# A change to a kernel

A Trainium2 kernel in Tile for eight cores. Each change is traced through the code before it is run; then its result is given, and at the end why.

## The reference

~~~python
import jax
import jax.numpy as jnp
from jax import lax
import numpy as np
D_MODEL = 1024
BATCH = 1
SEQ = 512
DEPTH = 2
CHUNK = 64
N_META = 16
N_HEADS_A = 8
HEAD_DIM = 64
D_A = N_HEADS_A * HEAD_DIM
N_IDX_HEADS = 8
IDX_DIM = HEAD_DIM
TOPK_MAX = 256
POOL_WINDOWS = (2, 4, 8, 16)
N_POOL_GROUPS = len(POOL_WINDOWS)
D_B = D_MODEL // 2
POOL_GROUP_DIM = D_B // N_POOL_GROUPS
Q_BLOCK = 128
ROPE_THETA = 10000.0
EPS = 1e-6
NEG_INF = -1e30
IN_WIDTHS = (D_A, HEAD_DIM, HEAD_DIM, D_A, D_B, D_B, N_IDX_HEADS * IDX_DIM, IDX_DIM, N_IDX_HEADS, 2 * D_MODEL)
D_IN = sum(IN_WIDTHS)
kernel_name = 'hybrid_dsa_pool_gated_block'
def rms_norm(x, g):
    xf = x.astype(jnp.float32)
    y = xf * lax.rsqrt(jnp.mean(xf * xf, axis=-1, keepdims=True) + EPS)
    return (y * g.astype(jnp.float32)).astype(x.dtype)
def rope_tables(length, dim):
    inv_freq = 1.0 / (ROPE_THETA ** (jnp.arange(0, dim, 2, dtype=jnp.float32) / dim))
    ang = jnp.arange(length, dtype=jnp.float32)[:, None] * inv_freq[None, :]
    ang = jnp.concatenate([ang, ang], axis=-1)
    return jnp.cos(ang), jnp.sin(ang)
def apply_rope(x, cos, sin):
    half = x.shape[-1] // 2
    xf = x.astype(jnp.float32)
    rot = jnp.concatenate([-xf[..., half:], xf[..., :half]], axis=-1)
    return (xf * cos + rot * sin).astype(x.dtype)
def chunk_id(pos):
    return jnp.where(pos < N_META, 0, 1 + (pos - N_META) // CHUNK)
def indexer_sparse_attention(q, k, v, q_idx, k_idx, w_idx, k_top):
    B, T = q.shape[0], q.shape[1]
    n_blk = -(-T // Q_BLOCK)
    t_pad = n_blk * Q_BLOCK
    def to_blocks(a):
        a = jnp.pad(a, [(0, 0), (0, t_pad - T)] + [(0, 0)] * (a.ndim - 2))
        return jnp.moveaxis(a.reshape((B, n_blk, Q_BLOCK) + a.shape[2:]), 1, 0)
    key_chunk = chunk_id(jnp.arange(T))
    query_chunk = chunk_id(jnp.arange(t_pad)).reshape(n_blk, Q_BLOCK)
    k_idx_f = k_idx.astype(jnp.float32)
    idx_scale = (N_IDX_HEADS ** -0.5) * (IDX_DIM ** -0.5)
    attn_scale = HEAD_DIM ** -0.5
    gather = jax.vmap(lambda table, ids: table[ids])
    def one_block(args):
        qb, qib, wib, qcb = args
        s = jnp.einsum('bqhd,bkd->bqhk', qib.astype(jnp.float32), k_idx_f)
        score = jnp.einsum('bqhk,bqh->bqk', jax.nn.relu(s), wib.astype(jnp.float32) * idx_scale)
        visible = key_chunk[None, :] <= qcb[:, None]
        score = jnp.where(visible[None], score, NEG_INF)
        _, sel = lax.top_k(score, k_top)
        valid = key_chunk[sel] <= qcb[None, :, None]
        kg = gather(k, sel)
        vg = gather(v, sel)
        logits = jnp.einsum('bqhd,bqkd->bqhk', qb, kg).astype(jnp.float32) * attn_scale
        logits = jnp.where(valid[:, :, None, :], logits, NEG_INF)
        p = jax.nn.softmax(logits, axis=-1).astype(vg.dtype)
        return jnp.einsum('bqhk,bqkd->bqhd', p, vg)
    out = lax.map(one_block, (to_blocks(q), to_blocks(q_idx), to_blocks(w_idx), query_chunk))
    return jnp.moveaxis(out, 0, 1).reshape(B, t_pad, N_HEADS_A, HEAD_DIM)[:, :T]
def multiscale_pool(u, pool_w, pool_b, pool_s):
    B, T, C = u.shape
    G = POOL_GROUP_DIM
    uf = u.astype(jnp.float32)
    cs = jnp.concatenate([jnp.zeros((B, 1, C), jnp.float32), jnp.cumsum(uf, axis=1)], axis=1)
    t1 = jnp.arange(1, T + 1, dtype=jnp.float32)
    means = []
    for g, w in enumerate(POOL_WINDOWS):
        csg = cs[..., g * G:(g + 1) * G]
        lag = jnp.concatenate([jnp.zeros((B, w, G), jnp.float32), csg[:, :T + 1 - w]], axis=1)
        cnt = jnp.minimum(t1, float(w))
        means.append((csg[:, 1:] - lag[:, 1:]) / cnt[None, :, None])
    pooled = (jnp.concatenate(means, axis=-1) - uf).astype(u.dtype).reshape(B, T, N_POOL_GROUPS, G)
    mixed = jnp.einsum('btgc,gcd->btgd', pooled, pool_w) + pool_b.reshape(N_POOL_GROUPS, G)
    return mixed.reshape(B, T, C) * pool_s
def hybrid_layer(x, norm_g, w_in, qn_g, kn_g, pool_w, pool_b, pool_s, w_a, w_b, w_out, cos, sin, k_top):
    B, T, _ = x.shape
    h = rms_norm(x, norm_g)
    proj = jnp.einsum('btd,de->bte', h, w_in)
    q, k, v, gate_a, u_b, gate_b, q_idx, k_idx, w_idx, merge = jnp.split(
        proj, np.cumsum(IN_WIDTHS)[:-1].tolist(), axis=-1)
    cos_h, sin_h = cos[:, None, :], sin[:, None, :]
    q = apply_rope(rms_norm(q.reshape(B, T, N_HEADS_A, HEAD_DIM), qn_g), cos_h, sin_h)
    k = apply_rope(rms_norm(k, kn_g), cos, sin)
    q_idx = apply_rope(q_idx.reshape(B, T, N_IDX_HEADS, IDX_DIM), cos_h, sin_h)
    k_idx = apply_rope(k_idx, cos, sin)
    attn = indexer_sparse_attention(q, k, v, q_idx, k_idx, w_idx, k_top).reshape(B, T, D_A)
    y_a = jnp.einsum('bte,ed->btd', attn * jax.nn.silu(gate_a), w_a)
    pooled = multiscale_pool(u_b, pool_w, pool_b, pool_s)
    y_b = jnp.einsum('bte,ed->btd', pooled * jax.nn.silu(gate_b), w_b)
    g_a, g_b = jnp.split(jax.nn.sigmoid(merge), 2, axis=-1)
    return x + jnp.einsum('btd,de->bte', g_a * y_a + g_b * y_b, w_out)
def setup_float32(seed: int = 0) -> dict:
    key = jax.random.key(0)
    ks = jax.random.split(key, 12)
    def nrm(k, shape, scale):
        return scale * jax.random.normal(k, shape, jnp.float32)
    return {
        'x': nrm(ks[0], (BATCH, SEQ, D_MODEL), 1.0),
        'meta_tokens': nrm(ks[1], (N_META, D_MODEL), 1.0),
        'norm_gain': 1.0 + nrm(ks[2], (DEPTH, D_MODEL), 0.05),
        'w_in': nrm(ks[3], (DEPTH, D_MODEL, D_IN), D_MODEL ** -0.5),
        'q_norm_gain': 1.0 + nrm(ks[4], (DEPTH, HEAD_DIM), 0.05),
        'k_norm_gain': 1.0 + nrm(ks[5], (DEPTH, HEAD_DIM), 0.05),
        'pool_w': nrm(ks[6], (DEPTH, N_POOL_GROUPS, POOL_GROUP_DIM, POOL_GROUP_DIM), POOL_GROUP_DIM ** -0.5),
        'pool_b': nrm(ks[7], (DEPTH, D_B), 0.02),
        'pool_scale': 1.0 + nrm(ks[8], (DEPTH, D_B), 0.1),
        'w_branch_a': nrm(ks[9], (DEPTH, D_A, D_MODEL), D_A ** -0.5),
        'w_branch_b': nrm(ks[10], (DEPTH, D_B, D_MODEL), D_B ** -0.5),
        'w_out': nrm(ks[11], (DEPTH, D_MODEL, D_MODEL), D_MODEL ** -0.5),
    }
def reference_float32(x, meta_tokens, norm_gain, w_in, q_norm_gain, k_norm_gain, pool_w, pool_b, pool_scale,
              w_branch_a, w_branch_b, w_out):
    B, S, _ = x.shape
    k_top = min(TOPK_MAX, S // 4)
    meta = jnp.broadcast_to(meta_tokens.astype(x.dtype)[None], (B, N_META, D_MODEL))
    h = jnp.concatenate([meta, x], axis=1)
    T = S + N_META
    cos, sin = rope_tables(T, HEAD_DIM)
    for l in range(DEPTH):
        h = hybrid_layer(h, norm_gain[l], w_in[l], q_norm_gain[l], k_norm_gain[l], pool_w[l], pool_b[l],
                         pool_scale[l], w_branch_a[l], w_branch_b[l], w_out[l], cos, sin, k_top)
    return h[:, N_META:]
_drawn_inputs = setup_float32
def setup_float32(seed=0):
    import zlib
    import numpy as np
    out = dict(_drawn_inputs(seed))
    spreads = {}
    factors = {'q_norm_gain': 8.0, 'k_norm_gain': 8.0, 'pool_b': 6.016}
    for name, (base, spread) in spreads.items():
        noise = np.random.default_rng([zlib.crc32(name.encode()), seed]).standard_normal(out[name].shape)
        drawn = base * np.exp(spread * noise) if base else spread * noise
        out[name] = jnp.asarray(drawn.astype(out[name].dtype))
    for name, factor in factors.items():
        out[name] = (out[name] * factor).astype(out[name].dtype)
    return out
def setup_inputs():
    return {k: jnp.asarray(v).astype(jnp.bfloat16) for k, v in setup_float32(0).items()}
def reference(**inputs):
    out = reference_float32(**{k: v.astype(jnp.float32) for k, v in inputs.items()})
    return jax.tree.map(lambda v: v.astype(jnp.bfloat16), out)
~~~

## The kernel

This version passes the check below. Parts that the changes do not touch are left out, as marked.

~~~python
import ml_dtypes
import numpy as np
from concourse import mybir
import concourse.bass as bass
from concourse.dve_ops import TENSOR_TENSOR_REDUCE_ADD_MIN
BF = mybir.dt.bfloat16
F16 = mybir.dt.float16
F32 = mybir.dt.float32
F32R = mybir.dt.float32r
A = mybir.AluOpType
AF = mybir.ActivationFunctionType
GROUPS = [list(range(8))]
NT = 80
EPS = 1e-6
NR = 11
def input_shard_spec():
    return {"x": (None, ("core_a", "core_b", "hbm"), None)}
def _core_tables():
    inv = (1.0 / (np.float32(10000.0) ** (np.arange(0, 64, 2, dtype=np.float32) / np.float32(64)))).astype(np.float32)
    tab = np.zeros((8, 128, 160 + 264 + 1), np.float32)
    for c in range(8):
        pos = np.concatenate([16 + 64 * c + np.arange(64), np.arange(16)]).astype(np.float32)
# ... lines 23 to 50 left out
def _pool_table():
    inv = np.zeros((4, 16), np.float32)
    for g, w in enumerate((2, 4, 8, 16)):
        inv[g] = w / np.minimum(np.arange(1, 17), w)
    return np.broadcast_to(inv.reshape(1, 64), (128, 64)).astype(np.float32)
def kernel(tc, ins, outs):
# ... lines 57 to 71 left out
    ):
        V, S, P, T = nc.vector, nc.scalar, nc.gpsimd, nc.tensor
        w_in = ins["w_in"]
        def pj(shape, dt=F32):
            return ppj.tile(shape, dt, name="pj", tag="pj")
        def lg(shape):
            return plg.tile(shape, F32, name="lg", tag="lg")
        xr = cst.tile([NT, 1024], BF, name="xr")
        nc.sync.dma_start(out=xr[0:64, :], in_=ins["x"][0])
        gb = cst.tile([128, 768], BF, name="gb")
        S.dma_start(out=gb[:], in_=gtab[:, :])
        nc.sync.dma_start(out=xr[64:80, :], in_=ins["meta_tokens"][:, :])
        sv0 = cst.tile([16, 128], BF, name="sv0")
        S.dma_start(out=sv0[:], in_=ins["norm_gain"].rearrange("l (k p) -> (l k) p", p=128))
        sg4 = cst.tile([4, 64], BF, name="sg4")
        def wsrc(l, a, b):
            return w_in[l].rearrange("(k p) n -> p k n", p=128)[:, :, a if b is None else slice(a, b)]
        W = [dict(), dict()]
        def load_w(l, key, gated=True):
            d = W[l]
            def dma(o, i):
                if gated:
                    P.memset(o[0:1, 0, 0:1], 0.0)
                nc.sync.dma_start(out=o, in_=i)
            if key == "I":
                t = wp.tile([128, 8, 584], BF, name="WI")
                dma(t[:, 0:4, :], wsrc(l, 2176, 2760)[:, 0:4, :])
                dma(t[:, 4:8, :], wsrc(l, 2176, 2760)[:, 4:8, :])
            elif key == "Q":
                t = wp.tile([128, 8, 640], BF, name="WQ")
                dma(t[:, :, 512:640], wsrc(l, 512, 640))
                dma(t[:, :, 0:512], wsrc(l, 0, 512))
            elif key == "U":
                t = wp.tile([128, 8, 512], BF, name="WU")
                dma(t[:], wsrc(l, 1152, 1664))
            elif key == "G":
                t = wp.tile([128, 8, 384], BF, name="WG")
                dma(t[:, :, 0:128], wsrc(l, bass.ds(pid_sp * 128 + (pid_sp >> 2) * 512 + 640, 128), None))
                dma(t[:, :, 128:384], wsrc(l, bass.ds(pid_sp * 256 + 2760, 256), None))
            elif key == "A":
                t = wp.tile([128, 4, 1024], BF, name="WA")
                dma(t[:], ins["w_branch_a"][l].rearrange("(k p) n -> p k n", p=128))
            elif key == "B":
                t = wp.tile([128, 4, 1024], BF, name="WB")
                dma(t[:], ins["w_branch_b"][l].rearrange("(k p) n -> p k n", p=128))
            elif key == "O":
                t = wp.tile([128, 8, 1024], BF, name="WO")
# ... lines 119 to 123 left out
        ct = cst.tile([128, 425], F32, name="ct")
# ... lines 125 to 128 left out
        pw = cst.tile([128, 8, 128], BF, name="pw")
        ps2 = cst.tile([128, 2], BF, name="ps2")
        psc = cst.tile([128, 2], F32, name="psc")
        pb4 = cst.tile([4, 2, 128], BF, name="pb4")
        pws = cst.tile([128, 8, 128], F16, name="pws")
        pbs = cst.tile([4, 2, 128], F16, name="pbs")
        ind = cst.tile([4, 4, NT], F16, name="ind")
        invt = cst.tile([128, 64], F32, name="invt")
        onesr = cst.tile([128, 128], F32R, name="onesr")
        V.memset(onesr[:].bitcast(F32), 1.0 / 1024.0)
        blkr = cst.tile([128, 128], F32R, name="blkr")
# ... lines 140 to 142 left out
        ones1 = cst.tile([128, 1], F32, name="ones1")
        V.memset(ones1[:], 1.0)
        neg = cst.tile([128, 1], F32, name="neg")
        V.memset(neg[:], -1.0)
        mm = cst.tile([128, 16 * NR - 126], F32, name="mm")
        V.memset(mm[:], -1e29)
        epsc = cst.tile([128, 2], F32, name="epsc")
        V.memset(epsc[:, 0:1], EPS)
        V.memset(epsc[:, 1:2], float(np.log(0.125)))
        zer = cst.tile([128, 512], BF, name="zer")
        V.memset(zer[:], 0.0)
        def pe_busy(n):
            t = lg([128, 512])
            for _ in range(n):
                T.matmul(t[:], lhsT=zer[:, 0:128], rhs=zer[:], start=True, stop=True)
        pe_busy(7)
        def pe_fill(n):
            t = pj([128, 512])
            for _ in range(n):
                T.matmul(t[:], lhsT=zer[:, 0:128], rhs=zer[:], start=True, stop=True)
        QI = cst.tile([128, 4, 2, 64], F16, name="QI")
        U = cst.tile([128, 4, 112], F32, name="U")
        P.memset(U[:], 0.0)
        send = wk.tile([128, 128], F32, name="send")
        P.memset(send[64:128, 64:96], 0.0)
        idb, sel = gb[:, 0:128], (gb[:, 128:256], gb[:, 640:768])
        gf = cst.tile([128, 640], F32, name="gf")
# ... lines 170 to 173 left out
        id16 = cst.tile([128, 128], F16, name="id16")
        vec = cst.tile([128, 40], F32, name="vec")
        ps = pj([128, 16], BF)
# ... lines 177 to 179 left out
        for hf in range(2):
# ... lines 181 to 185 left out
        xT = wk2.tile([128, 8, NT], F32, name="xT")
        g4 = cst.tile([64, 4], F32, name="g4")
        def small_vectors(step):
            if step == 1:
                ps = pj([128, 2, 4])
                T.matmul(ps[:, 0, :], lhsT=dup, rhs=g4[:], start=True, stop=True)
                T.matmul(ps[:, 1, :], lhsT=swd, rhs=g4[:], start=True, stop=True)
                V.tensor_copy(vec[:, 32:40].rearrange("p (i j l) -> p j i l", i=2, j=2), ps[:].rearrange("p j (i l) -> p j i l", i=2))
                return
            ps = pj([64, 4], BF)
            T.transpose(ps[:], sg4[:], idb[0:4, 0:4])
            V.tensor_copy(g4[:], ps[:])
        css = []
        def scaled_tables(l):
            cs = cst.tile([128, 4, NT], F32, name=f"cs{l}")
            for i in (1, 0):
                for j, tab in enumerate((cosT, sinT)):
                    col = 32 + 4 * i + 2 * j + l
                    P.tensor_scalar(out=cs[:, 2 * i + j, :], in0=tab, scalar1=vec[:, col : col + 1], scalar2=None, op0=A.mult)
            css.append(cs)
        def bc(ap, n):
            return ap.unsqueeze(1).broadcast_to([ap.shape[0], n, ap.shape[1]])
        def scale_pool(l):
            for g in range(4):
                S.activation(out=pws[:, 4 * l + g], in_=pw[:, 4 * l + g], func=AF.Copy, scale=0.5 / (1 << g))
        halves = [slice(0, 4), slice(4, 8)]
        hp = [slice(0, 64), slice(64, 128)]
        def norm_gain(xg, src, l, c):
            V.tensor_tensor(out=xg[:, c, :], in0=src, in1=vec[:, 8 * l + c.start : 8 * l + c.stop].unsqueeze(2).broadcast_to([128, c.stop - c.start, NT]), op=A.mult)
        def norm_half(hf, src, l, sq, xg):
            s = halves[hf]
            S.activation(out=sq[:, s, :], in_=src, func=AF.Square)
            norm_gain(xg, src, l, s)
        def norm_tiles():
            sq = wk.tile([128, 8, NT], F32R, name="sq", tag="LS")
            xg = wk.tile([128, 8, NT], F32, name="xg", tag="t25b")
            return sq, xg
        sq, xg = norm_tiles()
        for hf in range(2):
            norm_half(hf, xp[hf][:], 0, sq, xg)
        for l in range(2):
# ... lines 227 to 233 left out
            rstd = wk.tile([128, NT], F32, name="rstd")
# ... lines 235 to 240 left out
            h32 = wk.tile([128, 8, NT], F32, name="h32", tag="t25a")
            hi = wk.tile([128, 8, NT], F16, name="hi")
            lo = wk.tile([128, 8, NT], F16, name="lo")
# ... lines 244 to 251 left out
            hio = wk.tile([128, 8, 64], F16, name="hio")
            P.tensor_copy(hio[:], hi[:, :, 0:64])
            def proj(out, lhs, n=NT, parts=(0, 1)):
                srcs = [(hi, lo)[i] for i in parts]
                tot = 8 * len(srcs)
                i = 0
                for src in srcs:
                    for k in range(8):
                        T.matmul(out, lhsT=lhs(k), rhs=src[:, k, 0:n], start=i == 0, stop=i == tot - 1)
                        i += 1
            def cols(Wt, a, n):
                return lambda k: Wt[:, k, a : a + n]
            rest = (0,)
            WI, WQ, WU, WG = Wl["I"], Wl["Q"], None, None
            KI = wk.tile([128, 8, 2, 64], F16, name="KI")
            KIr = KI[:].rearrange("p r j f -> p r (j f)")
            KIm = wk.tile([128, 2, 16], F16, name="KIm")
            hall = wk.tile([128, 8, 8, 64], F16, name="hall")
            RV = wk.tile([128, 9, 128], F32, name="RV")
            RV16 = RV[:].bitcast(F16)
            snd = wk.tile([128, 8, 3, nt], F16, name="snd")
            rcv = wk.tile([128, 8, 3, nt], F16, name="rcv")
            shared = [KIr, hall[:], RV[:, 1:9, :], rcv[:]]
            if last:
                ofull = wk.tile([128, 2, 8, 256], BF, name="ofull")
                shared += [ofull[:, 0, :, 0:128], ofull[:, 0, :, 128:256], ofull[:, 1]]
            with tc.collective(replica_groups=GROUPS, shared_outs=shared, sems=len(shared)) as cc:
                ps0 = pj([64, NT])
                proj(ps0[:], cols(WI, 512, 64))
                raw = wk.tile([64, NT], F32, name="rawi")
# ... lines 282 to 287 left out
                kr = wk.tile([128, 2, NT], F32, name="kr")
                V.tensor_tensor(out=kr[:, 0, :], in0=psk[:, 0, :], in1=cosT, op=A.mult)
                V.tensor_tensor(out=kr[:, 1, :], in0=psk[:, 1, :], in1=sinT, op=A.mult)
                ks = wk.tile([128, NT], F32, name="ks")
                V.tensor_tensor(out=ks[:], in0=kr[:, 0, :], in1=kr[:, 1, :], op=A.add)
                kir = wk.tile([128, 2, 64], F16, name="kir")
# ... lines 294 to 318 left out
                WU, WG = Wl["U"], Wl["G"]
                qir = wk.tile([128, 4, 64], F32, name="qir")
                qt = wk.tile([128, 2, 4, 64], F32, name="qt")
                def q_half(g):
                    s = slice(2 * g, 2 * g + 2)
                    S.copy(out=qir[:, s, :], in_=psq[g][:, 0])
                    V.tensor_tensor(out=qt[:, 0, s, :], in0=qir[:, s, :], in1=bc(cosT[:, 0:64], 2), op=A.mult)
                def q_rot(g):
                    s = slice(2 * g, 2 * g + 2)
                    T.matmul(psq[g][:, 1].rearrange("p a b -> p (a b)"), lhsT=rot, rhs=qir[:, s, :].rearrange("p a b -> p (a b)"), start=True, stop=True, skip_group_check=True)
                    V.tensor_tensor(out=qt[:, 1, s, :], in0=psq[g][:, 1], in1=bc(sinT[:, 0:64], 2), op=A.mult)
                    V.tensor_tensor(out=qir[:, s, :], in0=qt[:, 0, s, :], in1=qt[:, 1, s, :], op=A.add)
                    S.copy(out=QI[:, s, 0, :], in_=qir[:, s, :])
                    S.copy(out=QI[0:64, s, 1, :], in_=QI[64:128, s, 0, :])
                    V.tensor_tensor(out=QI[64:128, s, 1, :], in0=qir[64:128, s, :], in1=QI[64:128, s, 0, :], op=A.subtract)
                    V.tensor_tensor(out=QI[64:128, s, 0, :], in0=qir[0:64, s, :], in1=QI[0:64, s, 0, :], op=A.subtract)
# ... lines 335 to 351 left out
                wrow = wk.tile([64, 8], F32, name="wrow")
                S.copy(out=wrow[:], in_=psw[:])
                if last:
                    xs = wk.tile([128, 512], F32, name="xs", tag="t25a")
                    xrow = [pj([64, 4, 128]) for _ in range(2)]
                    def xrows(hf):
                        for f in range(4):
                            T.transpose(xrow[hf][:, f, :], xT[:, 4 * hf + f, 0:64], ident)
# ... lines 360 to 363 left out
                wcol = wk.tile([128, 8], F32, name="wcol")
# ... lines 365 to 368 left out
                def score_mm(h):
# ... lines 370 to 375 left out
                    R = wk2.tile([128, 264], F32, name="R")
                    S.activation(out=R[:], in_=sp[:], func=AF.Relu)
                    c = h % 2
                    Sc = wk2.tile([128, 264], F32, name=f"Sc{c}")
# ... lines 380 to 386 left out
                rawk = wk.tile([64, NT], F32, name="rawk")
                vT = wk.tile([64, 16], F16, name="vT")
# ... lines 389 to 403 left out
                Sc = wk.tile([128, 264], F32, name="Sc")
# ... lines 405 to 409 left out
                qraw = wk.tile([128, 4, nt], F32, name="qraw")
                S.copy(out=qraw[:], in_=psq2[:, :, 0:nt])
                qsq = wk.tile([128, 4, nt], F32R, name="qsq")
# ... lines 413 to 418 left out
                ksq = wk.tile([128, NT], F32R, name="ksq")
                S.activation(out=ksq[:], in_=psk[:, 0, :], func=AF.Square)
                k2 = wk.tile([128, 4, NT], F32, name="k2")
# ... lines 422 to 428 left out
                krs = wk.tile([128, NT], F32, name="krs")
# ... lines 430 to 437 left out
                UW = wk.tile([128, 4, NT], F32, name="UW")
                for g in range(4):
                    S.activation(out=UW[:, g, :], in_=psu[:, g, :], func=AF.Copy, scale=float(2 << g))
                def gate_mm(ps, t, g):
                    for k in range(4 * g, 4 * g + 4):
                        T.matmul(ps[:], lhsT=WG[:, k, 128 * t : 128 * t + 128], rhs=hall[:, :, k, :], start=k == 0, stop=k == 7)
                def gate_tile(t):
                    ps = pj([128, 512])
                    gate_mm(ps, t, 0)
                    gate_mm(ps, t, 1)
                    return ps
                def sigmoid_steps(out, src, tmp):
                    return (
                        lambda: S.activation(out=tmp, in_=src, func=AF.Exp, scale=-1.0),
                        lambda: S.activation(out=tmp, in_=tmp, func=AF.Ln, bias=1.0),
                        lambda: S.activation(out=out, in_=tmp, func=AF.Exp, scale=-1.0),
                    )
                def sigmoid(out, src, tmp):
                    S.activation(out=tmp, in_=src, func=AF.Exp, scale=-1.0)
                    S.activation(out=tmp, in_=tmp, func=AF.Ln, bias=1.0)
                    S.activation(out=out, in_=tmp, func=AF.Exp, scale=-1.0)
# ... lines 459 to 465 left out
                rq = wk.tile([128, 4, nt], F32, name="rq")
                S.activation(out=rq[:], in_=psn, func=AF.Ln, bias=epsc[:, 0:1])
                S.activation(out=rq[:], in_=rq[:], func=AF.Exp, scale=-0.5, bias=epsc[:, 1:2])
                if not last:
                    P.tensor_scalar(out=psc[:], in0=ps2[:], scalar1=-1.0, scalar2=ct[:, 424:425], op0=A.add, op1=A.mult)
                    P.tensor_scalar(out=psc[:], in0=psc[:], scalar1=1.0, scalar2=None, op0=A.add)
                    thm = wk.tile([128, 2, 3, 16], F32, name="thm")
# ... lines 473 to 476 left out
                q1 = wk.tile([128, 2, 4, nt], F32, name="q1")
# ... lines 478 to 482 left out
                LN = 8 * NR
                LO = 128 - LN
                sw = wk.tile([128, 264], F32, name="sw")
                m8 = wk.tile([128, LN], F32, name="m8")
# ... lines 487 to 503 left out
                qs = wk.tile([128, 4, nt], F32, name="qs")
                QH = wk.tile([128, 4, 2, 64], F16, name="QH")
                QHm = wk.tile([128, 4, 2, 16], F16, name="QHm")
                khm = wk.tile([128, 2, 16], F16, name="khm")
# ... lines 508 to 513 left out
                def split_hi(X, c, copy=S.copy):
                    copy(out=X[:, :, 0, :], in_=qs[:, :, c])
                    copy(out=X[0:64, :, 1, :], in_=X[64:128, :, 0, :])
                def split_lo(X, c):
                    P.tensor_tensor(out=X[64:128, :, 1, :], in0=qs[64:128, :, c], in1=X[64:128, :, 0, :], op=A.subtract)
                    P.tensor_tensor(out=X[64:128, :, 0, :], in0=qs[0:64, :, c], in1=X[0:64, :, 0, :], op=A.subtract)
                graw = wk.tile([128, 8, 64], F32, name="graw")
                th0 = wk.tile([128, 8, 64], F32, name="th0")
                th1 = wk.tile([128, 8, 64], F32, name="th1")
# ... lines 523 to 532 left out
                AA = wk.tile([128, 13, 112], F32, name="AA")
                a1, a2, a3, a4 = AA[:, 0:4], AA[:, 4:7], AA[:, 8:10], AA[:, 12:13]
                asel = AA[:, 0:13:4]
                def pool_sums(part):
                    if part == 0:
                        P.tensor_copy(U[:, :, 32:48], RV16[:, bass.ds(pid_g, 1), 192:256].rearrange("p o (g t) -> p (o g) t", g=4))
                        P.tensor_tensor(out=a1[:, :, 1:112], in0=U[:, :, 1:112], in1=U[:, :, 0:111], op=A.add)
                        return
                    P.tensor_tensor(out=a2[:, :, 3:112], in0=a1[:, 1:4, 3:112], in1=a1[:, 1:4, 1:110], op=A.add)
                    P.tensor_tensor(out=a3[:, :, 7:112], in0=a2[:, 1:3, 7:112], in1=a2[:, 1:3, 3:108], op=A.add)
                    P.tensor_tensor(out=a4[:, :, 15:112], in0=a3[:, 1:2, 15:112], in1=a3[:, 1:2, 7:104], op=A.add)
                pooled = wk.tile([128, 4, nt], F16, name="pooled")
                def pool_diff():
                    P.tensor_tensor(out=pooled[:, :, 0:64], in0=asel[:, :, 48:112], in1=UW[:, :, 0:64], op=A.subtract)
                    if not last:
                        pmm = wk.tile([128, 4, 16], F32, name="pmm")
                        P.tensor_tensor(out=pmm[:], in0=asel[:, :, 16:32], in1=invc, op=A.mult)
                        P.tensor_tensor(out=pooled[:, :, 64:80], in0=pmm[:], in1=UW[:, :, 64:80], op=A.subtract)
                sga, sgb = rcv[:, 0:4, 0, :], rcv[:, 4:8, 0, :]
                def exchange_gates():
                    cc.remote_dma_broadcast_einops(rcv[:].rearrange("p r t f -> p r (t f)"), snd[:].rearrange("p r t f -> p r (t f)"), remote_sem=cc.sems[3], rearrange="R P S F -> S P R F")
                    cc.wait_inc(cc.sems[3], 16, acquire=[rcv[:]])
                    load_w(l, "O")
                    if l == 0:
                        for key in "IQ":
                            load_w(1, key)
                Vt = wk.tile([128, 5, 2, 64], F16, name="Vt")
                def v_tiles():
                    psv = pj([128, 5, 64])
                    for t in range(4):
                        for j in range(4):
                            T.matmul(psv[32 * j : 32 * j + 32, t, :], lhsT=RV16[0:64, 1 + 4 * (t % 2) + j, 128 + 32 * (t // 2) : 160 + 32 * (t // 2)], rhs=id16[0:64, 0:64], start=True, stop=True, tile_position=(0, 32 * j), skip_group_check=True)
                    T.matmul(psv[0:16, 4, :], lhsT=vT[0:64, :], rhs=id16[0:64, 0:64], start=True, stop=True, skip_group_check=True)
                    return psv
                def v_evac(psv, copy):
                    copy(out=Vt[:, 0:4], in_=psv[:, 0:4, :].unsqueeze(2).broadcast_to([128, 4, 2, 64]))
                    copy(out=Vt[0:16, 4], in_=psv[0:16, 4, :].unsqueeze(1).broadcast_to([16, 2, 64]))
                Ls = {}
                def logits(p):
                    L = lg([128, 1024])
                    Ls[p] = L[:, 240:768]
                    for o, n, src in (
                        (240, 256, lambda j: RV16[:, 1:9, 64 * j : 64 * j + 32]),
                        (496, 16, lambda j: khm[:, j, :]),
                        (512, 256, lambda j: RV16[:, 1:9, 64 * j + 32 : 64 * j + 64]),
                    ):
                        for j in range(2):
                            T.matmul(L[:, o : o + n], lhsT=QH[:, p], rhs=src(j), start=j == 0, stop=j == 1, skip_group_check=True)
                gate1 = gate_tile(1)
                psv = v_tiles()
                gate2 = gate_tile(2)
                logits(0)
                def merge_steps(t, ps):
                    return sigmoid_steps(snd[:, :, t, 0:64], ps[:].rearrange("p (r f) -> p r f", r=8), th1[:])
                def finish_gates():
                    pool_sums(0)
                    P.tensor_tensor(out=snd[:, :, 0, 0:64], in0=th0[:], in1=graw[:], op=A.mult)
                    if not last:
                        P.tensor_copy(snd[:, :, 1:3, 64:80], thm[:, 0, 1:3, :].unsqueeze(1).broadcast_to([128, 8, 2, 16]))
                        P.tensor_tensor(out=snd[:, :, 0, 64:80], in0=thm[:, 0, 0:1, :].broadcast_to([128, 8, 16]), in1=thm[:, 1, 0:1, :].broadcast_to([128, 8, 16]), op=A.mult)
                        split_hi(QHm, slice(64, 80), P.tensor_copy)
                        split_lo(QHm, slice(64, 80))
                    pool_sums(1)
                    if last:
                        pool_diff()
                    exchange_gates()
                    if not last:
                        pool_diff()
                        scaled_tables(1)
# ... lines 602 to 611 left out
                m8x = wk.tile([128, LN], F32, name="m8x")
                for hf in range(2):
                    V.tensor_copy(m8x[hp[hf], :], m8[hp[1 - hf], :])
                thr = wk.tile([128, 4], F32, name="thr")
                V.tensor_tensor(out=mm[:, 0 : LN - LO + 1], in0=m8[:, LO - 1 : LN], in1=m8x[:, LO - 1 : LN][:, ::-1], op=A.min)
                V.tensor_tensor(out=thr[:, 1:2], in0=m8[:, LN - 1 : LN], in1=m8x[:, LO - 1 : LO], op=A.is_gt)
                V.reduce_max(out=thr[:, 0:1], in_=mm[:], axis=mybir.AxisListType.X)
                if last:
                    po = pj([128, 3, 2, 64])
                    msc = po2 = pj([128, 512])
                    pf = po2[0:1, 128:129]
                else:
                    msc = pj([128, 512])
                    pf, pm_, pst = msc[0:1, 0:1], msc[:, 16:32], msc[0:16, 128:256]
                T.matmul(pf, lhsT=thr[:, 1:2], rhs=ones1[:], start=True, stop=True, skip_group_check=True)
                logits(1)
                M = wk.tile([128, 528], BF, name="M")
                fl = wk.tile([1, 1], mybir.dt.int32, name="fl")
                def mask(flag=False):
                    for hf in range(2):
                        V.tensor_scalar(out=M[hp[hf], 264 * hf : 264 * hf + 264], in0=Sc[hp[hf], :], scalar1=thr[hp[hf], 0:1], scalar2=-1e30, op0=A.is_lt, op1=A.mult)
                    if flag:
                        V.tensor_copy(fl[:], pf)
                    V.tensor_copy(M[hp[1], 0:264], M[hp[0], 0:264])
                    V.tensor_copy(M[hp[0], 264:528], M[hp[1], 264:528])
                sts, Ps, dgs, PTs = {}, {}, {}, {}
                def ttr_op(p, Lm):
                    V.custom_op(TENSOR_TENSOR_REDUCE_ADD_MIN, out=Lm[:], in0=Ls[p], in1=M[:], s0=3e38, s1=neg[:], accum_out=sts[p][:, 0:1])
                def ttr(p):
                    sts[p] = st = wk.tile([128, 2], F32, name=f"st{p}")
                    Lm = wk.tile([128, 528], F32, name=f"Lm{p % 3}")
                    ttr_op(p, Lm)
                    Ps[p] = wk.tile([128, 528], F16, name=f"P{p}")
                    return lambda: S.activation(out=Ps[p][:], in_=Lm[:], func=AF.Exp, scale=-1.0, bias=st[:, 0:1], accum_out=st[:, 1:2]), Lm
# ... lines 646 to 648 left out
                with tc.If(nfl > 0):
                    g8 = wk.tile([128, 128], F32, name="g8")
                    g8x = wk.tile([128, 128], F32, name="g8x")
# ... lines 652 to 666 left out
                if not last:
                    po = pj([128, 3, 2, 64])
                    po2 = pj([128, 512])
                if last:
                    psp = po2[:, 256:512].rearrange("p (a b) -> p a b", a=4)
                pom = po2[:, 128:256].rearrange("p (a b c) -> p a b c", a=4, b=2)
                def fill(n):
                    for _ in range(n):
                        T.matmul(po[:].rearrange("p a b c -> p (a b c)"), lhsT=zer[:, 0:128], rhs=zer[:, 0:384], start=True, stop=True, skip_group_check=True)
                if last:
                    fill(3)
                def normalize(out, tot):
                    V.reciprocal(out=tot, in_=tot)
                    V.tensor_scalar(out=out[:], in0=id16[:], scalar1=tot, scalar2=None, op0=A.mult)
                def diag(p):
                    dgs[p] = wk.tile([128, 128], F16, name=f"dg{p}")
                    normalize(dgs[p], sts[p][:, 1:2])
                PTm = wk.tile([16, 4, 2, 64], F16, name="PTm")
                pts = {}
                def sm_tr(p):
                    pts[p] = pt = lg([128, 512])
                    for hf in range(2):
                        for i in range(2):
                            T.matmul(pt[:, 256 * hf + 128 * i : 256 * hf + 128 * i + 128], lhsT=Ps[p][:, 272 * hf + 128 * i : 272 * hf + 128 * i + 128], rhs=dgs[p][:], start=True, stop=True, skip_group_check=True)
                    PTs[p] = wk.tile([128, 4, 2, 64], F16, name=f"PT{p}")
                def sm_meta(g):
                    o = po2[0:16, 256:512]
                    for p in (2 * g, 2 * g + 1):
                        T.matmul(o[:, 128 * (p % 2) : 128 * (p % 2) + 128], lhsT=Ps[p][:, 256:272], rhs=dgs[p][:], start=True, stop=True, skip_group_check=True)
                    S.copy(out=PTm[:, 2 * g : 2 * g + 2].rearrange("p a b c -> p (a b c)"), in_=o)
                def sm_evac(p, eng, half=None):
                    pt, PT = pts[p], PTs[p][:].rearrange("p a b c -> p (a b c)")
                    if half is None:
                        eng(out=PT, in_=pt)
                    else:
                        eng(out=PT[:, 0:256], in_=pt[:, 0:256])
                        half(out=PT[:, 256:512], in_=pt[:, 256:512])
                def sm_pv(p):
                    o = po[:, p].rearrange("p a b -> p (a b)") if p < 3 else po2[:, 0:128]
                    for t in range(5):
                        r = slice(0, 16 if t == 4 else 128)
                        x = PTm[:, p] if t == 4 else PTs[p][:, t]
                        T.matmul(o, lhsT=Vt[r, t].rearrange("k a b -> k (a b)"), rhs=x.rearrange("k b c -> k (b c)"), start=t == 0, stop=t == 4, skip_group_check=True)
                vcopy = lambda out, in_: V.tensor_copy(out, in_)
                scopy = lambda out, in_: S.copy(out=out, in_=in_)
                z = wk.tile([128, 8, nt], F16, name="z")
                za2 = wk.tile([128, 8, nt], F16, name="za2")
                zb2 = wk.tile([128, 8, nt], F16, name="zb2")
                zb = wk.tile([128, 4, nt], F16, name="zb")
                def branch_mm(key, src, hf, pool=pj):
                    ps = pool([128, 4, nt])
                    for j in range(4):
                        f = 4 * hf + j
                        for k in range(4):
                            T.matmul(ps[:, j, :], lhsT=Wl[key][:, k, 128 * f : 128 * f + 128], rhs=src[:, k, :], start=k == 0, stop=k == 3)
                    return ps
                def branch_gate(key, ps, dst, hf):
                    o = (0 if key == "A" else 4) + 2 * hf
                    V.tensor_tensor(out=dst[:, halves[hf], :].rearrange("p (r j) f -> p r j f", j=2), in0=ps[:].rearrange("p (r j) f -> p r j f", j=2), in1=rcv[:, o : o + 2, 1:3, :], op=A.mult)
                def branch(key, src, dst, hf):
                    branch_gate(key, branch_mm(key, src, hf), dst, hf)
                def pool_mix():
                    T.matmul(psp if last else psp[:], lhsT=pbs[:, l, :], rhs=ind[:, :, 0:nt], start=True, stop=False, skip_group_check=True)
                    for g in range(4):
                        T.matmul(psp[:, g, :], lhsT=pws[:, 4 * l + g, :], rhs=pooled[:, g, :], start=False, stop=True, skip_group_check=True)
                za = wk.tile([128, 4, nt], F16, name="za")
                def gate_za(part):
                    for h in range(2):
                        r = hp[h]
                        if part == 0:
                            V.tensor_tensor(out=za[r, 0:3, 0:64], in0=po[r, :, h, :], in1=sga[r, 0:3, 0:64], op=A.mult)
                        elif part == 1:
                            V.tensor_tensor(out=za[r, 3, 0:64], in0=po2[r, 64 * h : 64 * h + 64], in1=sga[r, 3, 0:64], op=A.mult)
                        else:
                            V.tensor_tensor(out=za[r, :, 64:80], in0=pom[r, :, h, :], in1=sga[r, :, 64:80], op=A.mult)
                e0()
                if not last:
                    sg2[2]()
                    finish_gates()
                logits(2)
                e1, _ = ttr(1)
                if not last:
                    v_evac(psv, vcopy)
                e1()
# ... lines 751 to 753 left out
                if last:
                    pool_mix()
                diag(0)
                e3, _ = ttr(3)
                if not last:
                    for p in range(4):
                        for j in range(2):
                            T.matmul(msc[32 * p : 32 * p + 32, 16:32], lhsT=QHm[:, p], rhs=khm[:, j, :], start=j == 0, stop=j == 1, tile_position=(0, 32 * p), skip_group_check=True)
                e3()
                fill(1 if last else 3)
                sm_tr(0)
                diag(1)
                if last:
                    V.tensor_tensor(out=zb[:], in0=psp, in1=sgb, op=A.mult)
                fill(2)
                sm_evac(0, vcopy)
# ... lines 770 to 772 left out
                if last:
                    bps = [branch_mm("B", zb, 0)]
                else:
                    psp = pj([128, 4, nt])
                    pool_mix()
# ... lines 778 to 784 left out
                sm_pv(0)
                sm_pv(1)
                if last:
                    bps.append(branch_mm("B", zb, 1))
                else:
                    mst = wk.tile([128, 3], F32, name="mst")
                    V.reduce_max(out=mst[:, 0:1], in_=pm_, axis=mybir.AxisListType.X)
                    V.tensor_scalar(out=mst[:, 1:2], in0=mst[:, 0:1], scalar1=-1.0, scalar2=None, op0=A.mult)
                    V.tensor_tensor(out=zb[:], in0=psp[:], in1=sgb, op=A.mult)
                    Pm = wk.tile([128, 16], F16, name="Pm")
                    S.activation(out=Pm[:], in_=pm_, func=AF.Exp, bias=mst[:, 1:2], accum_out=mst[:, 2:3])
                    dm = wk.tile([128, 128], F16, name="dm")
# ... lines 797 to 799 left out
                if last:
                    branch_gate("B", bps[0], zb2, 0)
                gate_za(0)
                gate_za(1)
                if last:
                    branch_gate("B", bps[1], zb2, 1)
                else:
                    T.matmul(pst, lhsT=Pm[:], rhs=dm[:], start=True, stop=True, skip_group_check=True)
                    PmT = wk.tile([16, 4, 2, 16], F16, name="PmT")
                    S.copy(out=PmT[:].rearrange("p a b c -> p (a b c)"), in_=pst)
                    scale_pool(1)
                    bps = [branch_mm("B", zb, 0, lg)]
                    T.matmul(pom, lhsT=Vt[0:16, 4].rearrange("k a b -> k (a b)"), rhs=PmT[:], start=True, stop=True, skip_group_check=True)
                    gate_za(2)
                    bps.append(branch_mm("B", zb, 1, lg))
                    for hf in range(2):
                        branch_gate("B", bps[hf], zb2, hf)
                for hf in range(2):
                    branch("A", za, za2, hf)
                    V.tensor_tensor(out=z[:, halves[hf], :], in0=za2[:, halves[hf], :], in1=zb2[:, halves[hf], :], op=A.add)
                if not last:
                    xn = wk2.tile([128, 8, NT], F32, name="xT")
                    sq, xg = norm_tiles()
                    pieces = (slice(0, 4), slice(4, 7), slice(7, 8))
                    for c in pieces:
                        ps = pj([128, 4, NT])
                        for f in range(c.start, c.stop):
                            for k in range(8):
                                T.matmul(ps[:, f - c.start, :], lhsT=Wl["O"][:, k, 128 * f : 128 * f + 128], rhs=z[:, k, :], start=k == 0, stop=k == 7)
                        V.scalar_tensor_tensor(out=xn[:, c, :], in0=ps[:, 0 : c.stop - c.start, :], scalar=1.0, in1=xT[:, c, :], op0=A.mult, op1=A.add)
                        S.activation(out=sq[:, c, :], in_=xn[:, c, :], func=AF.Square)
                        if c.start < 7:
                            norm_gain(xg, xn[:, c, :], 1, c)
                    norm_gain(xg, xn[:, c, :], 1, c)
                    xT = xn
                else:
                    ob = wk.tile([128, 2, 256], BF, name="ob")
                    dst = outs[0][0].rearrange("(r p) (h f) -> h p r f", p=64, h=2)
                    for i, (c0, n) in enumerate(((0, 128), (128, 128), (256, 256))):
                        acc = pj([128, 256])
                        for k in range(8):
                            for h in range(2):
                                c = 512 * h + c0
                                T.matmul(acc[hp[h], 0:n], lhsT=z[:, k, 0:64], rhs=Wl["O"][:, k, c : c + n], start=k == 0, stop=k == 7, skip_group_check=True)
                        o = ob[:, c0 // 256, c0 % 256 : c0 % 256 + n]
                        V.scalar_tensor_tensor(out=o, in0=acc[:, 0:n], scalar=1.0, in1=xs[:, c0 : c0 + n], op0=A.mult, op1=A.add)
                        dstt = shared[4 + i]
                        cc.remote_dma_broadcast_einops(dstt, o, remote_sem=cc.sems[4 + i], repeat="R p f -> S p R f")
                        cc.wait_inc(cc.sems[4 + i], 16, acquire=[dstt])
                        if i:
                            for h, eng in enumerate((nc.sync, S)):
                                eng.dma_start(out=dst[h][:, :, 256 * (i - 1) : 256 * i], in_=ofull[hp[h], i - 1])
~~~

## The check

Each version is built for the chip and then run in the instruction-level simulator with its race detector on. The run must end, and the outputs must be finite and agree with the reference within bounds. A version can fail by a data race, a semaphore race, a deadlock, NaN or inf, wrong values, a read of memory that it has not written, or a refusal by the build. The simulator fills memory that was never written with NaN and refuses most reads of bytes that still belong to an earlier tile. Tile gives a tile its slot at its first write; tiles of one tag take their slots in the order in which the code first writes them, while other ready work may be reordered; a deadlock over slots is found when the kernel is built.

## Change 1, to the kernel above

~~~diff
--- before.py
+++ after.py
@@ -617,7 +617,7 @@
                 V.tensor_tensor(out=thr[:, 1:2], in0=m8[:, LN - 1 : LN], in1=m8x[:, LO - 1 : LO], op=A.is_gt)
                 V.reduce_max(out=thr[:, 0:1], in_=mm[:], axis=mybir.AxisListType.X)
                 if last:
-                    po = pj([128, 3, 2, 64])
+                    po = pj([128, 4, 2, 64])
                     msc = po2 = pj([128, 512])
                     pf = po2[0:1, 128:129]
                 else:
@@ -665,14 +665,14 @@
                     mask()
                     ttr_op(0, Lm0)
                 if not last:
-                    po = pj([128, 3, 2, 64])
+                    po = pj([128, 4, 2, 64])
                     po2 = pj([128, 512])
                 if last:
                     psp = po2[:, 256:512].rearrange("p (a b) -> p a b", a=4)
                 pom = po2[:, 128:256].rearrange("p (a b c) -> p a b c", a=4, b=2)
                 def fill(n):
                     for _ in range(n):
-                        T.matmul(po[:].rearrange("p a b c -> p (a b c)"), lhsT=zer[:, 0:128], rhs=zer[:, 0:384], start=True, stop=True, skip_group_check=True)
+                        T.matmul(po[:].rearrange("p a b c -> p (a b c)"), lhsT=zer[:, 0:128], rhs=zer[:], start=True, stop=True, skip_group_check=True)
                 if last:
                     fill(3)
                 def normalize(out, tot):
@@ -702,11 +702,11 @@
                         eng(out=PT[:, 0:256], in_=pt[:, 0:256])
                         half(out=PT[:, 256:512], in_=pt[:, 256:512])
                 def sm_pv(p):
-                    o = po[:, p].rearrange("p a b -> p (a b)") if p < 3 else po2[:, 0:128]
-                    for t in range(5):
-                        r = slice(0, 16 if t == 4 else 128)
-                        x = PTm[:, p] if t == 4 else PTs[p][:, t]
-                        T.matmul(o, lhsT=Vt[r, t].rearrange("k a b -> k (a b)"), rhs=x.rearrange("k b c -> k (b c)"), start=t == 0, stop=t == 4, skip_group_check=True)
+                    o = po[:, p].rearrange("p a b -> p (a b)")
+                    for t in range(4):
+                        T.matmul(o, lhsT=Vt[:, t].rearrange("k a b -> k (a b)"), rhs=PTs[p][:, t].rearrange("k b c -> k (b c)"), start=t == 0, stop=False, skip_group_check=True)
+                def sm_pv_meta():
+                    T.matmul(po[:].rearrange("p a b c -> p (a b c)"), lhsT=Vt[0:16, 4].rearrange("k a b -> k (a b)"), rhs=PTm[:].rearrange("k a b c -> k (a b c)"), start=False, stop=True, skip_group_check=True)
                 vcopy = lambda out, in_: V.tensor_copy(out, in_)
                 scopy = lambda out, in_: S.copy(out=out, in_=in_)
                 z = wk.tile([128, 8, nt], F16, name="z")
@@ -734,9 +734,7 @@
                     for h in range(2):
                         r = hp[h]
                         if part == 0:
-                            V.tensor_tensor(out=za[r, 0:3, 0:64], in0=po[r, :, h, :], in1=sga[r, 0:3, 0:64], op=A.mult)
-                        elif part == 1:
-                            V.tensor_tensor(out=za[r, 3, 0:64], in0=po2[r, 64 * h : 64 * h + 64], in1=sga[r, 3, 0:64], op=A.mult)
+                            V.tensor_tensor(out=za[r, :, 0:64], in0=po[r, :, h, :], in1=sga[r, :, 0:64], op=A.mult)
                         else:
                             V.tensor_tensor(out=za[r, :, 64:80], in0=pom[r, :, h, :], in1=sga[r, :, 64:80], op=A.mult)
                 e0()
@@ -772,9 +770,6 @@
                 sm_meta(0)
                 if last:
                     bps = [branch_mm("B", zb, 0)]
-                else:
-                    psp = pj([128, 4, nt])
-                    pool_mix()
                 diag(2)
                 diag(3)
                 sm_tr(2)
@@ -782,11 +777,12 @@
                 sm_tr(3)
                 sm_evac(3, scopy)
                 sm_meta(1)
+                if not last:
+                    psp = pj([128, 4, nt])
+                    pool_mix()
                 sm_pv(0)
                 sm_pv(1)
-                if last:
-                    bps.append(branch_mm("B", zb, 1))
-                else:
+                if not last:
                     mst = wk.tile([128, 3], F32, name="mst")
                     V.reduce_max(out=mst[:, 0:1], in_=pm_, axis=mybir.AxisListType.X)
                     V.tensor_scalar(out=mst[:, 1:2], in0=mst[:, 0:1], scalar1=-1.0, scalar2=None, op0=A.mult)
@@ -797,11 +793,12 @@
                     normalize(dm, mst[:, 2:3])
                 sm_pv(2)
                 sm_pv(3)
+                sm_pv_meta()
                 if last:
                     branch_gate("B", bps[0], zb2, 0)
                 gate_za(0)
-                gate_za(1)
-                if last:
+                if last:
+                    bps.append(branch_mm("B", zb, 1))
                     branch_gate("B", bps[1], zb2, 1)
                 else:
                     T.matmul(pst, lhsT=Pm[:], rhs=dm[:], start=True, stop=True, skip_group_check=True)
@@ -814,19 +811,25 @@
                     bps.append(branch_mm("B", zb, 1, lg))
                     for hf in range(2):
                         branch_gate("B", bps[hf], zb2, hf)
+                aps = [branch_mm("A", za, hf) for hf in range(2)]
                 for hf in range(2):
-                    branch("A", za, za2, hf)
+                    branch_gate("A", aps[hf], za2, hf)
                     V.tensor_tensor(out=z[:, halves[hf], :], in0=za2[:, halves[hf], :], in1=zb2[:, halves[hf], :], op=A.add)
                 if not last:
                     xn = wk2.tile([128, 8, NT], F32, name="xT")
                     sq, xg = norm_tiles()
                     pieces = (slice(0, 4), slice(4, 7), slice(7, 8))
-                    for c in pieces:
-                        ps = pj([128, 4, NT])
+                    acc = [pool([128, 4, NT]) for pool in (pj, pj, lg)]
+                    def out_mm(i, hf):
+                        c = pieces[i]
                         for f in range(c.start, c.stop):
-                            for k in range(8):
-                                T.matmul(ps[:, f - c.start, :], lhsT=Wl["O"][:, k, 128 * f : 128 * f + 128], rhs=z[:, k, :], start=k == 0, stop=k == 7)
-                        V.scalar_tensor_tensor(out=xn[:, c, :], in0=ps[:, 0 : c.stop - c.start, :], scalar=1.0, in1=xT[:, c, :], op0=A.mult, op1=A.add)
+                            for k in range(4 * hf, 4 * hf + 4):
+                                T.matmul(acc[i][:, f - c.start, :], lhsT=Wl["O"][:, k, 128 * f : 128 * f + 128], rhs=z[:, k, :], start=k == 0, stop=k == 7, skip_group_check=True)
+                    for i in range(3):
+                        out_mm(i, 0)
+                    for i, c in enumerate(pieces):
+                        out_mm(i, 1)
+                        V.scalar_tensor_tensor(out=xn[:, c, :], in0=acc[i][:, 0 : c.stop - c.start, :], scalar=1.0, in1=xT[:, c, :], op0=A.mult, op1=A.add)
                         S.activation(out=sq[:, c, :], in_=xn[:, c, :], func=AF.Square)
                         if c.start < 7:
                             norm_gain(xg, xn[:, c, :], 1, c)
@@ -835,14 +838,20 @@
                 else:
                     ob = wk.tile([128, 2, 256], BF, name="ob")
                     dst = outs[0][0].rearrange("(r p) (h f) -> h p r f", p=64, h=2)
-                    for i, (c0, n) in enumerate(((0, 128), (128, 128), (256, 256))):
-                        acc = pj([128, 256])
-                        for k in range(8):
+                    pieces = ((0, 128), (128, 128), (256, 256))
+                    acc = [pj([128, 256]) for _ in pieces]
+                    def out_mm(i, hf):
+                        c0, n = pieces[i]
+                        for k in range(4 * hf, 4 * hf + 4):
                             for h in range(2):
                                 c = 512 * h + c0
-                                T.matmul(acc[hp[h], 0:n], lhsT=z[:, k, 0:64], rhs=Wl["O"][:, k, c : c + n], start=k == 0, stop=k == 7, skip_group_check=True)
+                                T.matmul(acc[i][hp[h], 0:n], lhsT=z[:, k, 0:64], rhs=Wl["O"][:, k, c : c + n], start=k == 0, stop=k == 7, skip_group_check=True)
+                    for i in range(3):
+                        out_mm(i, 0)
+                    for i, (c0, n) in enumerate(pieces):
+                        out_mm(i, 1)
                         o = ob[:, c0 // 256, c0 % 256 : c0 % 256 + n]
-                        V.scalar_tensor_tensor(out=o, in0=acc[:, 0:n], scalar=1.0, in1=xs[:, c0 : c0 + n], op0=A.mult, op1=A.add)
+                        V.scalar_tensor_tensor(out=o, in0=acc[i][:, 0:n], scalar=1.0, in1=xs[:, c0 : c0 + n], op0=A.mult, op1=A.add)
                         dstt = shared[4 + i]
                         cc.remote_dma_broadcast_einops(dstt, o, remote_sem=cc.sems[4 + i], repeat="R p f -> S p R f")
                         cc.wait_inc(cc.sems[4 + i], 16, acquire=[dstt])
~~~

### Trace

1. Hunks in order.
 - H1 and H2: `po` grows from `[128, 3, 2, 64]` to `[128, 4, 2, 64]` (PSUM, tag "pj"), and `fill` widens to `rhs=zer[:]`.
 - H3: `sm_pv` sends all four p to `po`, covers only t = 0..3, and never stops its group. The new `sm_pv_meta` adds t = 4 for all p at once.
 - H4: `gate_za(0)` reads all four p from `po`; part 1 is gone.
 - H5 and H6: for l = 0, `psp` and `pool_mix()` move behind `sm_meta(1)`. For l = 1, the second "B" branch moves.
 - H7: `sm_pv_meta()` is called after `sm_pv(3)`, `gate_za(1)` is dropped, and `bps[1]` is made later.
 - H8: both "A" products (`aps`) are issued before either gate. For l = 0 the out product uses three accumulators (pj, pj, lg), each filled in two k halves.
 - H9: for l = 1 the out product uses three pj accumulators, also in two k halves.

2. Size of `po`. 4·2·64 = 512 fp32 = 2048 bytes, exactly one bank, and one matmul may write 512 columns. `zer` is `[128, 512]` BF, so `zer[:]` matches the flattened `po`. The operands of `sm_pv_meta` are `Vt[0:16, 4]`, 16 by 128, and `PTm`, 16 by 4·2·64 = 512. The contraction over 16 rows is the same on both sides and both start at partition 0. The shapes are legal.

3. Writers of the operands in `sm_pv_meta`. `PTm` is filled by `S.copy(out=PTm[:, 2 * g : 2 * g + 2]...)` in `sm_meta(0)` and `sm_meta(1)`, both called earlier, and those two cover p = 0..3. `Vt[0:16, 4]` comes from `v_evac`. For l = 0 its call is printed before these uses. For l = 1 the call is not printed, but the old t = 4 read needed the same bytes at an earlier place. Nothing is read unwritten here.

4. Accumulation in `po`: does each column still carry its t = 0..3 sum when the meta matmul arrives? The Trainium skill (PSUM) states that a matmul with `first_mm` clears the has_written bits of the whole 2 KiB bank on the quadrants it writes, whichever bytes it writes. It also states that a matmul without that flag adds where the bit is set and overwrites where it is clear. The output spans 128 partitions, so all four quadrants are touched. By hand:
 - `sm_pv(0)`, t = 0, `start=True`: all bits of the bank are cleared, then columns 0..127 are written and set. t = 1..3 add. The sum over 512 keys stands, bits set on 0..127.
 - `sm_pv(1)`, t = 0, `start=True`: the bits on 0..127 are cleared and the data stays. Columns 128..255 are set, and t = 1..3 add.
 - `sm_pv(2)`: 128..255 cleared, 256..383 set.
 - `sm_pv(3)`: 256..383 cleared, 384..511 set. After its t = 3, bits are set only on 384..511.
 - `sm_pv_meta`, `start=False`, columns 0..511: 0..383 have clear bits and are overwritten by the meta product. Only 384..511 add.
 So `po[:, 0:3]` holds only the contribution of the 16 meta keys. The four tiles of ordinary keys are lost for p = 0, 1, 2, which is six of the eight heads.

5. Could another order rescue this? The matmuls complete in program order on TensorE, and any order that leaves four `start=True` writes before the meta matmul leaves at most one p with set bits. The old code had t = 4 inside each p, so a later clear touched finished data only. `skip_group_check=True` is on these matmuls, so no printed check is asked to object. The loss is finite and silent, and `gate_za(0)` multiplies it straight into `za`.

6. The l = 0 out product in H8. `out_mm(0, 0)` runs f = 0..3, k = 0..3, into `acc[0][:, f, :]`, columns 80f..80f+79 of one bank (4·80·4 = 1280 bytes). At f = 0, k = 0 sets bits on 0..79. f = 1, k = 0 with `start=k == 0` clears them. After f = 3 only columns 240..319 are set. `out_mm(0, 1)` then runs k = 4..7, all `start=False`. For f = 0 the k = 4 matmul finds clear bits and overwrites, so k = 0..3 is lost, then k = 5..7 add. The same happens to f = 1 and f = 2; f = 3 is right. In piece 1 (f = 4, 5, 6) f = 4 and 5 lose their half and f = 6 is right. Piece 2 has only f = 7 and is right. Five of eight feature blocks of `xn` lack half of the contraction, a second fault of the same kind.

7. The l = 1 out product in H9. `acc[i][hp[h], 0:n]`: h = 0 writes partitions 0..63 (quadrants 0, 1), h = 1 writes 64..127 (quadrants 2, 3). Each `acc[i]` is a tile of its own and two live tiles do not share a bank. The k = 0 clear for h = 1 leaves quadrants 0 and 1 alone, and a half has one start per quadrant pair. k = 4..7 add onto set bits. This loop is sound.

8. Slots of tag "pj". The pool's `bufs` stands in left-out lines. In the old l = 0 code `msc` (read later through `pm_` and `pst`), `po`, `po2` and `psp` lived together, so at least four slots exist. New, l = 0: `aps[0]` and `aps[1]` can follow `msc` (last read by the `PmT` copy) and `psp` (last read for `zb`). `acc[0]` and `acc[1]` can follow `po` and `po2`, whose last reads are `gate_za(0)` and `gate_za(2)`. `acc[2]` is in lg, behind the `bps` tiles that `branch_gate` reads. Each release precedes the request in the code.

9. Slots, l = 1: `po`, `po2`, `bps[0]`, `bps[1]`, then `aps[0]`, `aps[1]`, then three `acc`. `aps[0]` is written after `za`, when `po` and `po2` have had their last reads. `acc[2]`'s first write follows both "B" gates, and with four slots it waits only for the gate of `aps[0]`, which needs no `acc`. No cycle appears.

10. Move of `psp` (l = 0). `pool_mix` writes `psp` before `V.tensor_tensor(out=zb[:], in0=psp[:], ...)`, which remains behind it. Its inner start covers all 4·nt columns and the following matmuls add once, so it is unharmed. For l = 1, `zb` reads `psp` inside `po2` before `sm_meta(0)` overwrites columns 256..511 there; that order is unchanged. Dropping `gate_za(1)` removes the read of `po2[:, 0:128]`, which no line now writes.

11. Weighing. Building, slots and ordering show no obstacle in the printed lines. Step 4 gives a certain fault in both layers and step 6 another in layer 0; both yield finite, plausible numbers. Losing 512 ordinary keys in six heads, and half the contraction in five of eight blocks, lies far beyond rounding. The forecast is a run that ends with wrong values.

Verdict before the run: it gives wrong values (chance of passing: 3 in 100).

### Result

The version gave wrong values.

~~~text
AssertionError: relative error 4.086253e-01 > 2e-2
assert 0.4086253247855303 < 0.02
~~~

## Trying a fix

Steps 4 and 6 found both causes behind relative error 4.086253e-01 against 2e-2. The repair needs one bank clear before any partial sum: `sm_pv_meta` can open `po`, and only the first matmul of each layer-0 `acc[i]` may carry `start`. H9 stays.

~~~diff
--- before.py
+++ after.py
@@ -705,7 +705,7 @@
                     o = po[:, p].rearrange("p a b -> p (a b)")
                     for t in range(4):
-                        T.matmul(o, lhsT=Vt[:, t].rearrange("k a b -> k (a b)"), rhs=PTs[p][:, t].rearrange("k b c -> k (b c)"), start=t == 0, stop=False, skip_group_check=True)
+                        T.matmul(o, lhsT=Vt[:, t].rearrange("k a b -> k (a b)"), rhs=PTs[p][:, t].rearrange("k b c -> k (b c)"), start=False, stop=t == 3, skip_group_check=True)
                 def sm_pv_meta():
-                    T.matmul(po[:].rearrange("p a b c -> p (a b c)"), lhsT=Vt[0:16, 4].rearrange("k a b -> k (a b)"), rhs=PTm[:].rearrange("k a b c -> k (a b c)"), start=False, stop=True, skip_group_check=True)
+                    T.matmul(po[:].rearrange("p a b c -> p (a b c)"), lhsT=Vt[0:16, 4].rearrange("k a b -> k (a b)"), rhs=PTm[:].rearrange("k a b c -> k (a b c)"), start=True, stop=False, skip_group_check=True)
                 vcopy = lambda out, in_: V.tensor_copy(out, in_)
                 scopy = lambda out, in_: S.copy(out=out, in_=in_)
@@ -781,4 +781,5 @@
                     psp = pj([128, 4, nt])
                     pool_mix()
+                sm_pv_meta()
                 sm_pv(0)
                 sm_pv(1)
@@ -794,5 +795,4 @@
                 sm_pv(2)
                 sm_pv(3)
-                sm_pv_meta()
                 if last:
                     branch_gate("B", bps[0], zb2, 0)
@@ -825,5 +825,5 @@
                         for f in range(c.start, c.stop):
                             for k in range(4 * hf, 4 * hf + 4):
-                                T.matmul(acc[i][:, f - c.start, :], lhsT=Wl["O"][:, k, 128 * f : 128 * f + 128], rhs=z[:, k, :], start=k == 0, stop=k == 7, skip_group_check=True)
+                                T.matmul(acc[i][:, f - c.start, :], lhsT=Wl["O"][:, k, 128 * f : 128 * f + 128], rhs=z[:, k, :], start=k == 0 and f == c.start, stop=k == 7, skip_group_check=True)
                     for i in range(3):
                         out_mm(i, 0)
~~~

The 512-column meta matmul clears and sets the whole `po` bank, so every `sm_pv` adds. In `acc[i]` the first matmul clears; each later block overwrites at k = 0 and adds afterwards. The meta product now waits for `PTm` before `sm_pv(0)`, but `sm_meta(1)` already precedes it. No tile or slot request is added. The remaining risk is a hidden slot fault. Chance of passing: 88 in 100.

The patched version passed the check.

The pass confirms that the two sets of edits together cure both faults; neither was run alone, and the patched version was not run on a chip. The one 512-column meta product, the k halves and the later `psp` stay. What it gives up is some freedom of order: `sm_pv(0)` now stands behind `sm_pv_meta`, which needs both copies into `PTm`. In layer 0 the repair also needs the first matmul of each `acc[i]` to run before the other `f` blocks of that bank, and the pass bears this out for the order that was built. The layer-1 accumulators needed no edit, since their two starts touch separate quadrants.

## Why change 1 failed

The rule is the one that step 4 takes from the Trainium skill's PSUM page. Before the change, each p in `po` and each f in the out product received its last matmul before the next `start=True` in its bank, so a later clear touched only finished sums.

The same page reports the rule as measured on trn2, with no error raised, so a chip would give wrong numbers too. No run separates the two faults' shares of the error.

The trace in hindsight. Step 4 decided it, and step 6 found the second fault of the same kind; both hold.

Step 5 is too broad: "any order that leaves four `start=True` writes before the meta matmul leaves at most one p with set bits". If t = 1..3 of a p ran after the last start, they would set its bits again. Its t = 0 tile would still be overwritten, so no such order rescues the sum, and the code's order is the one step 4 replays.

Steps 8 and 9 rested on left-out pool lines. The patched version keeps the same tile requests, and its pass settles that the slots build and that moving `psp` does no harm.

To carry over. When accumulation groups in one PSUM bank are split so that another group starts before the earlier one has received its last matmul, replay the has_written bits per column and quadrant. Check that no `start=True` reaches a bank and quadrant where another group has begun and still has matmuls to come. Check also that a group opened without `start=True` finds its bits clear, or adds onto data that is meant to stand.
